# A change to a kernel

A Trainium2 kernel in raw Bass. Each change is traced through the code before it is run; then its result is given, and at the end why.

## The inputs

From the reference program:

~~~python
D_MODEL = 1024
BATCH = 1
SEQ = 1024
DEPTH = 1
DEC_BATCH = 1
DEC_SEQ = 32
PAST_LEN = 512
CHUNK = 64
N_META = 16
Q_BLOCK = 128
META_PAD = Q_BLOCK - N_META
RET_HEADS = 4
RET_QK_DIM = D_MODEL // 8
RET_V_DIM = D_MODEL // 4
RET_QK_W = RET_HEADS * RET_QK_DIM
RET_V_W = RET_HEADS * RET_V_DIM
FOX_HEADS = 8
FOX_DIM = D_MODEL // 8
FOX_W = FOX_HEADS * FOX_DIM
D_FF = 4 * D_MODEL
ROPE_BASE = 10000.0
EPS = 1e-6
NEG_INF = -1e30
IN_SIZES = (RET_QK_W, RET_QK_W, RET_V_W, RET_V_W, FOX_W, FOX_W, FOX_W, FOX_HEADS, D_MODEL, D_MODEL)
IN_W = 2 * RET_QK_W + 2 * RET_V_W + 3 * FOX_W + FOX_HEADS + 2 * D_MODEL
kernel_name = "hybrid_retention_fox_stream_step"
_drawn_inputs = setup_inputs
def setup_inputs(seed: int = 0) -> dict:
    key = jax.random.key(seed)
    ks = jax.random.split(key, 20)
    nrm = jax.random.normal
    x_prompt = nrm(ks[0], (BATCH, SEQ, D_MODEL), jnp.float32)
    x_sample = nrm(ks[1], (DEC_BATCH, DEC_SEQ, D_MODEL), jnp.float32)
    state_ret = 0.3 * nrm(ks[2], (DEPTH, DEC_BATCH, RET_HEADS, RET_QK_DIM, RET_V_DIM), jnp.float32)
    cache_fox_k = nrm(ks[3], (DEPTH, DEC_BATCH, PAST_LEN, FOX_HEADS, FOX_DIM), jnp.float32)
    cache_fox_v = nrm(ks[4], (DEPTH, DEC_BATCH, PAST_LEN, FOX_HEADS, FOX_DIM), jnp.float32)
    b_forget = jnp.linspace(1.0, 5.0, FOX_HEADS, dtype=jnp.float32)[None, :] + 0.1 * nrm(ks[5], (DEPTH, FOX_HEADS), jnp.float32)
    cache_fox_logf = jax.nn.log_sigmoid(
        b_forget[:, None, None, :] + 0.5 * nrm(ks[6], (DEPTH, DEC_BATCH, PAST_LEN, FOX_HEADS), jnp.float32))
    meta_tokens = nrm(ks[7], (N_META, D_MODEL), jnp.float32)
    norm1_g = 1.0 + 0.02 * nrm(ks[8], (DEPTH, D_MODEL), jnp.float32)
    w_in = nrm(ks[9], (DEPTH, D_MODEL, IN_W), jnp.float32) * D_MODEL ** -0.5
    q_norm_g = 1.0 + 0.02 * nrm(ks[10], (DEPTH, FOX_DIM), jnp.float32)
    k_norm_g = 1.0 + 0.02 * nrm(ks[11], (DEPTH, FOX_DIM), jnp.float32)
    ret_gn_g = 1.0 + 0.02 * nrm(ks[12], (DEPTH, RET_V_W), jnp.float32)
    w_ret_out = nrm(ks[13], (DEPTH, RET_V_W, D_MODEL), jnp.float32) * RET_V_W ** -0.5
    w_fox_out = nrm(ks[14], (DEPTH, FOX_W, D_MODEL), jnp.float32) * FOX_W ** -0.5
    w_o = nrm(ks[15], (DEPTH, D_MODEL, D_MODEL), jnp.float32) * D_MODEL ** -0.5
    norm2_g = 1.0 + 0.02 * nrm(ks[16], (DEPTH, D_MODEL), jnp.float32)
    w_ff1 = nrm(ks[17], (DEPTH, D_MODEL, D_FF), jnp.float32) * D_MODEL ** -0.5
    w_ff2 = nrm(ks[18], (DEPTH, D_FF, D_MODEL), jnp.float32) * D_FF ** -0.5
    return {"x_prompt": x_prompt, "x_sample": x_sample, "state_ret": state_ret,
            "cache_fox_k": cache_fox_k, "cache_fox_v": cache_fox_v, "cache_fox_logf": cache_fox_logf,
            "meta_tokens": meta_tokens, "norm1_g": norm1_g, "w_in": w_in, "b_forget": b_forget,
            "q_norm_g": q_norm_g, "k_norm_g": k_norm_g, "ret_gn_g": ret_gn_g,
            "w_ret_out": w_ret_out, "w_fox_out": w_fox_out, "w_o": w_o, "norm2_g": norm2_g,
            "w_ff1": w_ff1, "w_ff2": w_ff2}
def setup_inputs(seed=0):
    import zlib
    import numpy as np
    out = dict(_drawn_inputs(seed))
    spreads = {}
    factors = {'q_norm_g': 186.898, 'ret_gn_g': 22.17, 'norm2_g': 9.279}
    for name, (base, spread) in spreads.items():
        noise = np.random.default_rng([zlib.crc32(name.encode()), seed]).standard_normal(out[name].shape)
        drawn = base * np.exp(spread * noise) if base else spread * noise
        out[name] = __import__('jax').numpy.asarray(drawn.astype(out[name].dtype))
    for name, factor in factors.items():
        out[name] = (out[name] * factor).astype(out[name].dtype)
    return out
~~~

## The kernel

This version passes the check below. Parts that the changes do not touch are left out, as marked.

~~~python
from contextlib import ExitStack
import concourse.bass as bass
from concourse import mybir
F32 = mybir.dt.float32
F32R = mybir.dt.float32r
ALU = mybir.AluOpType
ACT = mybir.ActivationFunctionType
AX = mybir.AxisListType
P = 128
D = 1024
KC = D // P
SEQ = 1024
NT = SEQ // P
NS = 32
NM = 16
NPAST = 512
NC = NPAST // P
TOUT = SEQ + NS
TALL = TOUT + NM
# ... lines 20 to 30 left out
def hybrid_step(nc, x_prompt, x_sample, state_ret, cache_k, cache_v, cache_logf, meta, norm1_g, w_in,
# ... lines 32 to 65 left out
        return nc.dram_tensor(name, shape, dt, kind="Internal").ap()
    pq = dram("q_rows", (NM + SEQ, D))
    sq = dram("q_rows_sample", (NS, D))
    prv = dram("rv_rows", (NM + SEQ, D))
    srv = dram("rv_rows_sample", (NS, D))
    rot = dram("rotated", (8, P, TALL))
    gates = dram("gates", (3 * KC, P, TOUT))
    negc = dram("neg_cumsum", (2, FH, SEQ + NM + NPAST + NS), F32R)
    foxT = dram("fox_out_T", (KC, P, TOUT))
    retT = dram("ret_out_T", (KC, P, TOUT))
    hrow = dram("h_rows", (TOUT, D))
    xh = sb("act_hi", [P, KC, TPAD], F32R)
    xl = sb("act_lo", [P, KC, TPAD], F32R)
    raw = sb("w_raw", [P, 2, UNIT])
    wh = sb("w_hi", [P, 4, UNIT], F32R)
    wl = sb("w_lo", [P, 4, UNIT], F32R)
    ident = sb("ident", [P, P])
    identr = sb("ident_r", [P, P], F32R)
    maskf = sb("mask", [P, P])
    maskr = sb("mask_r", [P, P], F32R)
    onesr = sb("ones_r", [P, P], F32R)
    stat = sb("stat", [P, 8, 18])
    gnT = sb("gn_gain", [P, KC])
    mx = sb("neg_max", [P, 2])
    lsum = sb("row_sum", [P, 2])
    linv = sb("row_sum_inv", [P, 2])
    bfT = sb("b_forget_col", [FH, 1])
    def arena(sizes):
        with ExitStack() as s:
            return [sb(n, shape, dt, s) for n, shape, dt in sizes]
    xt, xn, g1, xsq = arena([("x_rows", [P, NQ, D], F32), ("xn_rows", [P, 2, D], F32), ("norm1_bc", [P, D], F32), ("x_squares", [P, 2, D], F32)])
    lfc, cosT, sinT, rows, gq, gk, cst, crow, lfr, nchl, junk, lf = arena([
        ("lf_tmp", [FH, 2, TALL], F32), ("cos", [P, TALL], F32), ("sin", [P, TALL], F32),
# ... lines 99 to 114 stand in the diff
        ("rv_rows_sb", [P, NT, RV], F32), ("rv_rows_m", [NM, RV], F32), ("rv_rows_s", [NS, RV], F32),
        ("y_raw", [P, NQ, RV], F32), ("bn_stats", [P, NQ, 8], F32), ("ret_gate_T", [P, 2, TOUT], F32),
        ("attention_end", [P, 312], F32), ("sample_state", [P, RV], F32), ("rqT", [P, TALL], F32),
        ("rkT", [P, TALL], F32), ("decay", [P, 264], F32)])
    _, _, _, araw0, _, mtmp, _, araw1 = arena([
        ("stage_kept2", [P, 2, TALL], F32), ("merged_T_kept", [P, KC, TOUT], F32), ("ret_state_kept", [P, RV], F32),
        ("ret_out_back0", [P, 3, TOUT], F32), ("x_again_kept", [P, 3008], F32), ("gated", [P, 2, 352], F32),
        ("kept", [P, 1504], F32), ("ret_out_back1", [P, 3, TOUT], F32)])
    hsb, hn, xrow, g2, hsq = arena([("h_sb", [P, NQ, D], F32), ("hn_rows", [P, 2, D], F32),
                               ("x_again", [P, 2, NQ, 256], F32), ("norm2_bc", [P, D], F32), ("h_squares", [P, 2, D], F32)])
    yT, hback, yout, uh, ul, relu, usq = arena([
        ("y_T", [P, KC, TOUT], F32), ("h_back", [P, 2, D], F32), ("y_rows", [P, 2, D], F32),
        ("u_hi", [P, 4, TOUT], F32R), ("u_lo", [P, 4, TOUT], F32R), ("relu", [P, 2, 352], F32), ("u", [P, 2, 352], F32)])
    pd = ctx.enter_context(nc.psum_tensor("ps_dense", [P, NB, 512], F32))
    pt = ctx.enter_context(nc.psum_tensor("ps_turn", [P, 2, 512], F32))
    ps = ctx.enter_context(nc.psum_tensor("ps_scores", [P, 3 * 512], F32))
    po = ctx.enter_context(nc.psum_tensor("ps_out", [P, 512], F32))
    w_in_s = [sem(f"w_landed{i}") for i in range(2)]
    w_hi_s = sem("w_hi_ready")
    w_lo_s = sem("w_lo_ready")
    mm_done = sem("dense_done")
    bank_free = sem("dense_read")
    const_in = sem("const_landed")
    const_ok = sem("const_ready")
    pad_ok = sem("pad_zeroed")
    x_in = [sem(f"x_landed{i}") for i in range(NQ)]
    dch = sem("dve_chain")
    a_ssq = sem("ssq_ready")
    a_root = sem("root_ready")
    v_norm = sem("rows_normed")
    t_done = [sem("turned0"), sem("turned1")]
    t_read = [sem("turn_read0"), sem("turn_read1")]
# ... lines 147 to 150 left out
    class At:
        def __init__(self, first, step=0, i=None):
            self.first, self.step, self.i = first, step, i
        def __add__(self, k):
            return At(self.first + k, self.step, self.i)
        def __sub__(self, k):
            return self + (-k)
        def mod(self, m):
            assert self.i is None or self.step % m == 0
            return self.first % m
        def times(self, m, plus=0):
            return At(self.first * m + plus, self.step * m, self.i).v
        def over(self, m):
            assert self.i is None or self.step % m == 0
            return At(self.first // m, self.step // m, self.i)
        @property
        def v(self):
            return self.first if self.i is None else self.i * self.step + self.first
    STRIPS = 16
# ... lines 170 to 173 left out
    U_RET, N_RET = U_FOX + 8, N_FOX + 24
    U_WO, N_WO = U_RET + 8, N_RET + 24
    U_MLP, N_MLP = U_WO + 8, N_WO + 4 * NQ
# ... lines 177 to 180 left out
    ST_STRIP = 48
    ST_TURN = ST_STRIP * STRIPS
    ST_GB = ST_TURN + 64 * FH
# ... lines 184 to 194 left out
    def split_lo(dve, u):
        dve.wait_ge(w_hi_s, (u + 1).v)
        nc.vector.tensor_tensor(wl[:, ring(u), :], raw[:, u.mod(2), :], wh[:, ring(u), :],
                                ALU.subtract).then_inc(w_lo_s, 1)
# ... lines 199 to 294 left out
    NKEY = SEQ + NM
    def turn_prologue(q):
        if q < 2:
            return [(qrow[:, 4 * q + x, :], x * P, P) for x in range(4)], [(qT[:, 512 * q:512 * q + 512], 0, 512)]
        if q < 4:
            z = q - 2
            return ([(krow[:, 4 * z + x, :], x * P, P) for x in range(4)],
                    [(kT[:, NM + 512 * z:NM + 512 * z + 512], 0, 512)])
        if q == 4:
            return ([(kcrow[:, 0, :], 0, P), (qsrow[:], P, NS), (kmrow[:], P + 32, NM), (ksrow[:], P + 64, NS)],
                    [(kcT[:, 0:P], 0, P), (qT[:, SEQ:TOUT], P, NS), (kT[:, 0:NM], P + 32, NM),
                     (kT[:, NKEY:NKEY + NS], P + 64, NS)])
        return [(kcrow[:, x + 1, :], x * P, P) for x in range(3)], [(kcT[:, P:], 0, 3 * P)]
    def prob_block(j, b):
        if j == NT:
            return b * P, (P if b < NC else NS)
        return (0, NM) if b == NT else (NM + b * P, P)
    def read_group(eng_copy, g):
# ... lines 313 to 317 left out
        if j == NT:
            eng_copy(pT[:, 0, 0:NS], pt[:, bank, 0:NS])
            eng_copy(pT[:, 1:NC, 0:NS], pt[:, bank, P:P + 3 * NS].rearrange("p (b w) -> p b w", b=3))
            return eng_copy(pT[0:NS, NC, 0:NS], pt[0:NS, bank, P + 3 * NS:P + 4 * NS])
        width = P
        full = [b for b in blocks if prob_block(j, b)[1] == P]
        if full:
            n = len(full)
            last = eng_copy(pT[:, full[0]:full[0] + n, 0:width],
                            pt[:, bank, 0:n * width].rearrange("p (b w) -> p b w", b=n))
        for x, b in enumerate(blocks):
            k = prob_block(j, b)[1]
            if k != P:
                last = eng_copy(pT[0:k, b, 0:width], pt[0:k, bank, x * width:x * width + width])
# ... lines 332 to 334 left out
    CH = [(TOUT, NM)] + [(i * P, P) for i in range(NT)] + [(SEQ, NS)]
# ... lines 336 to 346 left out
    stored = sem("stored")
# ... lines 348 to 364 left out
    def _(sp):
# ... lines 366 to 380 left out
        sp.dma_start(xt[NS:NS + NM, NT, :], meta).then_inc(x_in[NT], 16)
# ... lines 382 to 397 left out
        def load_qk(h):
            hc = bass.ds(h.times(P), P)
            for dst, src in ((qrow[:], pq[NM:, hc].rearrange("(i p) d -> p i d", p=P)), (qsrow[:], sq[:, hc]),
                             (krow[:], pk[NM:, hc].rearrange("(i p) d -> p i d", p=P)), (kmrow[:], pk[0:NM, hc]),
                             (ksrow[:], sk[:, hc]), (kcrow[:], ck[:, hc].rearrange("(i p) d -> p i d", p=P))):
                sp.dma_start(dst, src).then_inc(ld_qk, 16)
        def load_v(h):
            hc = bass.ds(h.times(P), P)
            for dst, src in ((vrow[:], pv[NM:, hc].rearrange("(i p) d -> p i d", p=P)), (vmrow[:], pv[0:NM, hc]),
                             (vsrow[:], sv[:, hc]), (vcrow[:], cv[:, hc].rearrange("(i p) d -> p i d", p=P))):
                sp.dma_start(dst, src).then_inc(ld_v, 16)
            row = negc[:, bass.ds(h.v, 1), :].rearrange("a b n -> a (b n)")
            sp.dma_start(ncr[0:2, :].bitcast(F32), row.bitcast(F32)).then_inc(ld_n, 16)
# ... lines 411 to 413 left out
        sp.wait_ge(stored, 8 * ST_STRIP)
# ... lines 415 to 418 left out
        sp.wait_ge(stored, 12 * ST_STRIP)
# ... lines 420 to 438 left out
        def load_gate(x, kind):
            sp.wait_ge(bank_free, N_FOX + 3 * (x - 1))
            sp.dma_start(stage[:, x % 2, 0:TOUT], gates[3 * (x % 8) + kind]).then_inc(g_in[x % 2], 16)
# ... lines 442 to 444 left out
        def load_ret_v(r):
            c = slice(r * RV, r * RV + RV)
            for dst, src in ((rvrow[:], prv[NM:, c].rearrange("(i p) d -> p i d", p=P)), (rvm[:], prv[0:NM, c]),
# ... lines 448 to 454 left out
        sp.wait_ge(stored, ST_TURN + 64 * 7)
# ... lines 456 to 461 left out
        sp.wait_ge(stored, ST_GB)
        load_ret_gate(0)
        for r in range(RH):
# ... lines 465 to 468 left out
            if r == 2:
                sp.wait_ge(stored, ST_RET)
# ... lines 471 to 489 left out
            if r == 1:
                sp.wait_ge(stored, ST_RET - 16)
# ... lines 492 to 501 left out
        def wo_units(s):
            for j in range(2):
                load_unit(sp, At(U_WO + 2 * s + j), wout[:, 4 * j:4 * j + 4, 256 * s:256 * s + 256])
# ... lines 505 to 517 left out
        wo_units(3)
        sp.wait_ge(bank_free, N_WO + 2 * NQ)
        load_x(3)
        with sp.Fori(0, 8) as g:
            for q in range(4):
                load_unit(sp, At(U_MLP + q, 8, g), wf1[:, :, bass.ds(g * 512 + q * P, P)])
            for q in range(4):
                load_unit(sp, At(U_MLP + 4 + q, 8, g), wf2[:, bass.ds(g * 4, 4), 256 * q:256 * q + 256])
        sp.wait_ge(h_st, 128)
        sp.wait_ge(a_lo, A_NORM2)
        def hload(i):
            n = P if i < NT else NS
            sp.dma_start(hback[0:n, i % 2, :], hrow[i * P:i * P + n, :]).then_inc(hb_in[i % 2], 16)
        hload(0)
        hload(1)
        for i in range(NQ):
            sp.wait_ge(y_rd, 2 * i + 2)
            n = P if i < NT else NS
            sp.dma_start(yp[i * P:i * P + P, :] if i < NT else ys, yout[0:n, i % 2, :]).then_inc(y_st[i % 2], 16)
            if i + 2 < NQ:
                hload(i + 2)
        sp.wait_ge(y_st[0], 16 * 5)
        sp.wait_ge(y_st[1], 16 * 4)
        sp.wait_ge(lf_st, 64)
        sp.wait_ge(stored, ST_RET)
        sp.wait_ge(r_sto, RH * 64)
    @block.gpsimd
    def _(pool):
        nc.gpsimd.memset(xt[:, NT, :], 0.0).then_inc(pad_ok, 1)
        def store_strip(s, prompt, sample, c, normed, n=None):
            if normed:
                pool.wait_ge(strip_ok, (s + 1).v)
            else:
                pool.wait_ge(bank_free, (n + NQ).v)
            src = rows[:, s.mod(2)]
            pool.dma_start(prompt[NM:, c].rearrange("(i p) d -> p i d", p=P), src[:, 0:NT, :]).then_inc(stored, 16)
            pool.dma_start(sample[:, c], src[0:NS, NT, :]).then_inc(stored, 16)
            pool.dma_start(prompt[0:NM, c], src[NS:NS + NM, NT, :]).then_inc(stored, 16)
            pool.wait_ge(stored, s.times(ST_STRIP, ST_STRIP))
        def store_logf():
            pool.wait_ge(nc_ok, 1)
            pool.dma_start(negc.rearrange("a h n -> h a n").bitcast(F32), nchl[:].bitcast(F32)).then_inc(lf_st, 16)
            pool.wait_ge(lf_r, 1)
            pool.dma_start(plf[NM:, :].rearrange("(i p) h -> p i h", p=P), lfr[:, 0:NT, :]).then_inc(lf_st, 16)
            pool.dma_start(slf, lfr[0:NS, NT, :]).then_inc(lf_st, 16)
            pool.dma_start(plf[0:NM, :], lfr[NS:NS + NM, NT, :]).then_inc(lf_st, 16)
            pool.wait_ge(lf_st, 64)
        store_logf()
        for s in range(4):
            store_strip(At(s), pq, sq, slice(256 * s, 256 * s + 256), True)
        for kind, (p_rows, s_rows) in ((1, (pk, sk)), (2, (pv, sv)), (3, (prv, srv))):
            with pool.Fori(0, 2) as i:
                for s in range(2):
                    store_strip(At(4 * kind + s, 2, i), p_rows, s_rows, bass.ds(i * 512 + 256 * s, 256), kind == 1,
                                At(N_STRIP + NQ * (4 * kind + s), 2 * NQ, i))
            if kind == 1:
                nc.gpsimd.memset(ncr[:].bitcast(F32), 0.0).then_inc(ncr_zero, 1)
        def row_of(x, h, m=1, k=0):
            return x[bass.ds(h.times(m, k), 1)].rearrange("a p n -> (a p) n")
        with pool.Fori(0, FH // 2) as i:
            for b in range(2):
                h = At(b, 2, i)
                pool.wait_ge(unit_v, h.times(1, 1))
                pool.dma_start(row_of(rot, h), stage[:, b, :]).then_inc(stored, 16)
                pool.wait_ge(stored, h.times(64, ST_TURN + 16))
                pool.wait_ge(bank_free, h.times(9, N_TURN + 6))
                pool.dma_start(row_of(gates, h, 3, 0), stage[:, 1 - b, 0:TOUT]).then_inc(stored, 16)
                pool.wait_ge(stored, h.times(64, ST_TURN + 32))
                pool.wait_ge(o_read, h.times(9, O0 + 9))
                pool.dma_start(row_of(foxT, h), fst[:]).then_inc(stored, 16)
                pool.wait_ge(stored, h.times(64, ST_TURN + 48))
                pool.wait_ge(bank_free, h.times(9, N_TURN + 9))
                pool.dma_start(row_of(gates, h, 3, 1), stage[:, b, 0:TOUT]).then_inc(stored, 16)
                pool.wait_ge(stored, h.times(64, ST_TURN + 64))
        nc.gpsimd.memset(yraw[:, NT, :], 0.0)
        nc.gpsimd.memset(bns[:, NT, :], 1.0).then_inc(yz_ok, 1)
        def ret_head(r, gb):
            def store_gb(q):
                pool.wait_ge(bank_free, r.times(12, N_GB + 3 * q + 3))
                pool.dma_start(row_of(gates, r, 12, 3 * q + 2), stage[:, q % 2, 0:TOUT]).then_inc(stored, 16)
                pool.wait_ge(stored, r.times(64, ST_GB + 16 * q + 16))
            if gb:
                store_gb(0)
                store_gb(1)
            pool.wait_ge(r_bd, r.times(NCH, NCH))
            pool.dma_start(row_of(pst, r), state[:]).then_inc(r_sto, 16)
            pool.dma_start(row_of(sst, r), s0s[:]).then_inc(r_sto, 16)
            pool.wait_ge(r_sto, r.times(64, 32))
            if gb:
                store_gb(2)
            pool.wait_ge(r_tr, r.times(5, 5))
            for e in range(2):
                pool.dma_start(row_of(retT, r, 2, e), rgT[:, e, :]).then_inc(r_sto, 16)
            pool.wait_ge(r_sto, r.times(64, 64))
            if gb:
                store_gb(3)
        for half in range(2):
            with pool.Fori(0, 2) as i:
                ret_head(At(2 * half, 1, i), half == 0)
        pool.wait_ge(a_lo, A_M)
        nc.gpsimd.memset(hsb[:, NT, :], 0.0).then_inc(hz_ok, 1)
        for s in range(4):
            c = slice(256 * s, 256 * s + 256)
            pool.wait_ge(bank_free, N_WO + NQ * (s + 1))
            pool.dma_start(hrow[0:SEQ, c].rearrange("(i p) d -> p i d", p=P), hsb[:, 0:NT, c]).then_inc(h_st, 16)
            pool.dma_start(hrow[SEQ:, c], hsb[0:NS, NT, c]).then_inc(h_st, 16)
            pool.wait_ge(h_st, 32 * (s + 1))
        pool.wait_ge(v_norm, 2 * NQ)
        nc.gpsimd.memset(yT[:], 0.0).then_inc(y_zero, 1)
    @block.tensor
# ... lines 628 to 634 stand in the diff
            turned_step(pe, At(j), 0, c, w)
        def strip(u, n):
            pe.wait_ge(w_lo_s, (u + 2).v)
            for i in range(NQ):
                strip_step(pe, n + i, u, i)
        def logf_turns():
            pe.wait_ge(small_in, 80)
            for c in range(NC):
                mm = nc.tensor.transpose(pt[0:FH, 0, c * P:c * P + P], crow[:, c, :], ident[:])
            mm.then_inc(t_done[0], 1)
            pe.wait_ge(lf_ok, 1)
            for i in range(NQ):
                w = P if i < NT else NS + NM
                mm = nc.tensor.transpose(pt[0:w, 1, FH * i:FH * i + FH], lf[:, i * P:i * P + w], ident[0:FH, 0:FH])
            mm.then_inc(t_done[1], 1)
        for s in range(4):
            strip(At(U_STRIP + 2 * s), At(N_STRIP + NQ * s))
            if s == 0:
                logf_turns()
        for kind in range(1, 4):
            with pe.Fori(0, 2) as i:
                for s in range(2):
                    strip(At(U_STRIP + 8 * kind + 2 * s, 4, i), At(N_STRIP + NQ * (4 * kind + s), 2 * NQ, i))
        T_READ0 = (1, 1)
        def tgroup(h, g):
            j, blocks, bank = GROUPS[g]
            pe.wait_ge(t_read[bank], h.times(PER_BANK[bank], T_READ0[bank] + nth(g)))
            if j < 0:
                for src, c, n in turn_prologue(blocks)[0]:
                    mm = nc.tensor.transpose(pt[:, bank, c:c + n], src, ident[0:n, 0:n])
            else:
                for x, b in enumerate(blocks):
                    c, k = prob_block(j, b)
                    m, o = (NS, P + (x - 1) * NS) if j == NT and x else (P, x * P)
                    mm = nc.tensor.transpose(pt[0:k, bank, o:o + m], prob[0:m, j % 2, c:c + k], ident[0:m, 0:m])
# ... lines 670 to 673 left out
        def scores(h, j):
# ... lines 675 to 678 left out
            if j < NT:
                n = NM + P * (j + 1)
                for a in range(0, n, 512):
                    b = min(n, a + 512)
                    d0 = max(a, n - P)
                    nc.tensor.matmul(ps[:, a:b], qT[:, j * P:j * P + P], kT[:, a:b], start=True, stop=False)
                    mm = nc.tensor.matmul(ps[:, a:b], onesr[:], ncr[:, a:b], start=False, stop=(d0 >= b))
                    if d0 < b:
                        mm = nc.tensor.matmul(ps[:, d0:b], identr[:], maskr[:, d0 - n + P:b - n + P], start=False, stop=True)
            else:
                q, o1 = qT[:, SEQ:TOUT], onesr[:, 0:NS].bitcast(F32)
                nr = ncr[:].bitcast(F32)
                nc.tensor.matmul(ps[0:NS, 0:512], q, kcT[:], start=True, stop=False)
                nc.tensor.matmul(ps[0:NS, 0:512], o1, nr[:, NKEY:NKEY + NPAST], start=False, stop=True)
                nc.tensor.matmul(ps[0:NS, 512:512 + NS], q, kT[:, NKEY:NKEY + NS], start=True, stop=False)
                nc.tensor.matmul(ps[0:NS, 512:512 + NS], o1, nr[:, NKEY + NPAST:], start=False, stop=False)
# ... lines 695 to 700 left out
        def weigh(h, j):
# ... lines 702 to 710 left out
            if j == NT:
                parts = [(b, vcrow[:, b, :], pT[:, b, 0:w]) for b in range(NC)] + [(NC, vsrow[:], pT[0:NS, NC, 0:w])]
            else:
                parts = [(b, vrow[:, b, :], pT[:, b, 0:w]) for b in range(j + 1)] + [(NT, vmrow[:], pT[0:NM, NT, 0:w])]
# ... lines 715 to 808 left out
        for s in range(4):
            u, n = At(U_WO + 2 * s), At(N_WO + NQ * s)
# ... lines 811 to 861 left out
    def _(act):
# ... lines 863 to 894 left out
        def logf_rows():
            act.wait_ge(t_done[1], NQ + 1)
            nc.scalar.copy(lfr[:, 0:NT, :], pt[:, 1, 0:NT * FH].rearrange("p (i h) -> p i h", h=FH)).then_inc(t_read[1], 1)
            nc.scalar.copy(lfr[0:NS + NM, NT, :], pt[0:NS + NM, 1, NT * FH:NQ * FH]).then_inc(lf_r, 1)
# ... lines 899 to 904 left out
                nc.scalar.activation(stat[:, 2, :], stat[:, 1, :], ACT.Sqrt).then_inc(a_root, 1)
            if squares:
                for i in range(NQ):
                    act.wait_ge(bank_free, (n + i + 1).v)
                    for e in range(2):
                        ins = nc.scalar.activation(junk[:, 2 * i + e, :], rows[:, s.mod(2), i, e * P:e * P + P], ACT.Square,
                                                   accum_out=stat[:, 0, 2 * i + e:2 * i + e + 1])
                ins.then_inc(ssq2, 1)
        strip(At(0), False, True)
        logf_rows()
        with act.Fori(0, 3) as i:
            for s in range(2):
                strip(At(1 + s, 2, i), True, True)
        strip(At(7), True, True)
        strip(At(8), True, False)
        strip(At(9), False, False)
        with act.Fori(0, 3) as i:
            for s in range(2):
                strip(At(10 + s, 2, i), False, False)
        def exps(h, j):
            act.wait_ge(m_done, h.times(9, j + 1))
            m, n = (P, NM + P * (j + 1)) if j < NT else (NS, NPAST + NS)
            nc.scalar.activation(prob[0:m, j % 2, 0:n], ps[0:m, 0:n], ACT.Exp, bias=mx[0:m, j % 2:j % 2 + 1],
                                 accum_out=lsum[0:m, j % 2:j % 2 + 1]).then_inc(e_done, 1)
        def reads(h, gs):
            for g in gs:
                if GROUPS[g][2] == 1:
                    act.wait_ge(t_done[1], h.times(PER_BANK[1], T_ATT[1] + nth(g) + 1))
                    read_group(lambda o, i_: nc.scalar.copy(o, i_), g).then_inc(t_read[1], 1)
        def turn_split(h, x):
            split_hi(act, At(U_TURN + 3 * h.first + x, 3 * h.step, h.i),
                     At(N_TURN + 9 * h.first + 3 * x - 6, 9 * h.step, h.i))
# ... lines 937 to 943 stand in the diff
                    reads(h, step_groups(j - 1))
                    if j in (1, 3, 5):
                        turn_split(h, {1: 2, 3: 3, 5: 4}[j])
                reads(h, step_groups(8))
        def open_gate(x, i=None, step=0):
            act.wait_ge(g_in[x % 2], At(16 * (x // 2 + 1), 8 * step, i).v)
            nc.scalar.activation(stage[:, x % 2, 0:TOUT], stage[:, x % 2, 0:TOUT], ACT.Sigmoid).then_inc(g_ok, 1)
        def ret_head(r, fox):
            def split(x):
                split_hi(act, At(U_GB + 4 * r.first + x, 4, r.i), At(N_GB + 12 * r.first + 3 * x - 6, 12, r.i))
            split(2)
            if fox:
                open_gate(0, r.i, 4)
                open_gate(1, r.i, 4)
            act.wait_ge(ld_s, r.times(48, 48))
            nc.scalar.activation(rgT[:], rgT[:], ACT.Silu).then_inc(r_g, 1)
            split(3)
            if fox:
                open_gate(2, r.i, 4)
            split(4)
            act.wait_ge(r_v, r.times(1, 1))
            nc.scalar.activation(stat[:, 2, 0:NQ], stat[:, 1, 0:NQ], ACT.Sqrt).then_inc(a_root, 1)
            if fox:
                open_gate(3, r.i, 4)
            split(5)
        with act.Fori(0, 2) as i:
            ret_head(At(0, 1, i), False)
        act.wait_ge(f_in, 16 * KC)
        for j in range(3):
            act.wait_ge(mm_done, N_FOX - 2 + j)
            resplit_hi(j, m_rows)
        with act.Fori(0, 2) as i:
# ... lines 976 to 989 left out
        for s in range(4):
            for j in range(2):
                split_hi(act, At(U_WO + 2 * s + 2 + j), At(N_WO + NQ * s))
# ... lines 993 to 1026 left out
    def _(dve):
# ... lines 1028 to 1050 left out
        for i in range(NQ):
            if i % 3 == 0:
                norm1_batch(i // 3)
            norm_row(i, xt, xn, g1, (0, 0))
            if i:
                turn_rows_dve(dve, i - 1, 0)
            if i == 3:
                split_lo(dve, At(0))
            if i == 6:
                forget_read(0)
                split_lo(dve, At(1))
                split_lo(dve, At(2))
        turn_rows_dve(dve, NQ - 1, 0)
        forget_read(1)
        forget_read(2)
        dve.wait_ge(bank_free, 3)
        nc.vector.scalar_tensor_tensor(lfc[:, 1, :], lf[:], -1.0, lf[:], ALU.mult, ALU.max).then_inc(lf_raw, 1)
        def logf_rest():
            dve.wait_ge(small_in, 80)
            dve.wait_ge(lf_e, 1)
            link(dve, nc.vector.memset(lfc[:, 0, :], 1.0), ch)
            nc.vector.scalar_tensor_tensor(lf[:], lf[:], 0.0, lfc[:, 1, :], ALU.min, ALU.subtract).then_inc(lf_ok, 1)
            dve.wait_ge(lf_ok, 1)
            one = lfc[:, 0, :]
            dve.wait_ge(t_done[0], NQ + 1)
            nc.vector.tensor_copy(cst[:, NKEY:NKEY + NPAST], pt[0:FH, 0, :]).then_inc(t_read[0], 1)
            dve.wait_ge(t_read[0], 1)
            nc.vector.tensor_tensor_scan(cst[:, 0:NM], one[:, 0:NM], lf[:, TOUT:TALL], 0.0, ALU.mult, ALU.add).then_inc(o_read, 1)
            dve.wait_ge(o_read, 1)
            link(dve, nc.vector.tensor_tensor_scan(cst[:, NM:NKEY], one[:, 0:SEQ], lf[:, 0:SEQ], cst[:, NM - 1:NM], ALU.mult, ALU.add), ch)
            link(dve, nc.vector.tensor_tensor_scan(cst[:, NKEY:NKEY + NPAST], one[:, 0:NPAST], cst[:, NKEY:NKEY + NPAST], 0.0, ALU.mult, ALU.add), ch)
            link(dve, nc.vector.tensor_tensor_scan(cst[:, NKEY + NPAST:], one[:, 0:NS], lf[:, SEQ:TOUT], cst[:, NKEY + NPAST - 1:NKEY + NPAST], ALU.mult, ALU.add), ch)
            link(dve, nc.vector.tensor_scalar(nchl[:, 0, :], cst[:], -1.0, None, ALU.mult), ch)
# ... lines 1084 to 1096 stand in the diff
                    dve.wait_ge(ssq2, s.v)
                    nc.vector.tensor_scalar(stat[:, 1, :], stat[:, 0, :], 1.0 / P, EPS, ALU.mult, ALU.add).then_inc(ssq_v, 1)
                if i == 1:
                    dve.wait_ge(a_root, (s + 3).v)
                    root_end(dve, 18, scale, ch)
                if 1 <= i <= 3:
                    for x in range(3 * i - 3, 3 * i):
                        for e in range(2):
                            r = rows[:, 1 - s.mod(2), x, e * P:e * P + P]
                            ins = nc.vector.scalar_tensor_tensor(r, r, stat[:, 5, 2 * x + e:2 * x + e + 1], gain[:], ALU.mult, ALU.mult)
                if i == 3:
                    ins.then_inc(strip_ok, 1)
        strip(At(0))
        logf_rest()
        for first, gain, scale in ((1, gq, SCALE), (5, gk, 1.0)):
            c0 = ch[0]
            with dve.Fori(0, 2) as i:
                ch[0] = At(c0.first, 10, i)
                for s in range(2):
                    strip(At(first + s, 2, i), gain, scale)
                assert ch[0].first == c0.first + 10
            ch[0] = At(c0.first + 20)
        strip(At(9))
        with dve.Fori(0, 3) as i:
            for s in range(2):
                strip(At(10 + s, 2, i))
        def maxes(h, j):
            dve.wait_ge(s_done, h.times(9, j + 1))
            m, n = (P, NM + P * (j + 1)) if j < NT else (NS, NPAST + NS)
            nc.vector.tensor_reduce(mx[0:m, j % 2:j % 2 + 1], ps[0:m, 0:n], AX.X, ALU.max, negate=True).then_inc(m_done, 1)
        def scale_probs(h, j):
            dve.wait_ge(e_done, h.times(9, E0 + j + 1))
            m, n = (P, NM + P * (j + 1)) if j < NT else (NS, NPAST + NS)
            link(dve, nc.vector.reciprocal(linv[0:m, j % 2:j % 2 + 1], lsum[0:m, j % 2:j % 2 + 1]), ch)
            nc.vector.tensor_scalar(prob[0:m, j % 2, 0:n], prob[0:m, j % 2, 0:n], linv[0:m, j % 2:j % 2 + 1], None,
                                    ALU.mult).then_inc(p_done, 1)
        def reads(h, gs):
            for g in gs:
                if GROUPS[g][2] == 0:
                    dve.wait_ge(t_done[0], h.times(PER_BANK[0], T_ATT[0] + nth(g) + 1))
                    read_group(lambda o, i_: nc.vector.tensor_copy(o, i_), g).then_inc(t_read[0], 1)
        def out_read(h, j):
            dve.wait_ge(o_done, h.times(9, j + 1))
            if j == 0:
                dve.wait_ge(stored, h.times(64, ST_TURN - 16))
            w = NS if j == NT else P
            nc.vector.tensor_copy(fst[:, j * P:j * P + w], po[:, 0:w]).then_inc(o_read, 1)
        def turn_split(h, x):
            split_lo(dve, At(U_TURN + 3 * h.first + x, 3 * h.step, h.i))
        def turn_read(h, t):
            x, j = t // 3, t % 3
            c, w = (T3 if x == 0 else O3)[j]
            n = At(N_TURN + 9 * h.first + t, 9 * h.step, h.i)
            slot = (h.first + x) % 2
            if j == 0:
                dve.wait_ge(stored, h.times(64, ST_TURN + (-32, 0, 16)[x]))
            dve.wait_ge(mm_done, (n + 1).v)
            z = pd[:, n.mod(NB), 0:w]
            if x:
                nc.vector.tensor_copy(stage[:, slot, c:c + w], z).then_inc(bank_free, 1)
                return
            tmp = rtmp[:, n.mod(2)]
            nc.vector.tensor_tensor(tmp[:, 0, 0:w], z, cosT[:, c:c + w], ALU.mult)
            nc.vector.tensor_tensor(tmp[0:64, 1, 0:w], z[64:P], sinT[64:P, c:c + w], ALU.mult)
            nc.vector.tensor_tensor(tmp[64:P, 1, 0:w], z[0:64], sinT[0:64, c:c + w], ALU.mult).then_inc(bank_free, 1)
            dve.wait_ge(bank_free, (n + 1).v)
# ... lines 1163 to 1169 stand in the diff
                h = At(b, 2, i)
# ... lines 1171 to 1177 stand in the diff
                    scale_probs(h, j - 1)
                    maxes(h, j)
                    if j in (2, 5, 8):
                        turn_read(h, {2: 3, 5: 5, 8: 7}[j])
                    reads(h, step_groups(j - 1))
                    if j in (1, 3, 6):
                        turn_read(h, {1: 2, 3: 4, 6: 6}[j])
                    out_read(h, j - 1)
                    if j in (1, 3, 5):
                        turn_split(h, {1: 2, 3: 3, 5: 4}[j])
                scale_probs(h, 8)
                reads(h, step_groups(8))
                turn_read(h, 8)
                out_read(h, 8)
        ch[0] = At(c0.first + 9 * FH)
        def ret_ad(r, c):
            c0_, m = CH[c]
            dve.wait_ge(r_a, r.times(NCH, c + 1))
            if c >= 2:
                dve.wait_ge(r_b, r.times(NCH, c - 1))
            kcol = D_COL + (C_KM if c == 0 else (C_KS if c == NCH - 1 else C_KP))
            if c:
                nc.vector.tensor_tensor(sTd[0:m, c % 2, 0:m], ps[0:m, 0:m], dec[0:m, 0:m], ALU.mult)
                nc.vector.tensor_tensor(qg[:, c % 2, 0:m], rqT[:, c0_:c0_ + m], dec[:, D_GQ:D_GQ + m], ALU.mult)
            nc.vector.tensor_scalar(kd[0:m, c % 2, :], pt[0:m, 0, 0:P], dec[0:m, kcol:kcol + 1], None, ALU.mult).then_inc(r_ad, 1)
        def ret_bd(r, c):
            c0_, m = CH[c]
            dve.wait_ge(r_b, r.times(NCH, c + 1))
            U = ps[:, 1024:1024 + RV]
            if c == 0:
                nc.vector.tensor_copy(state[:], U).then_inc(r_bd, 1)
                return
# ... lines 1210 to 1216 left out
        def gated(n, gate_count, slot, m, c, w, first):
            dve.wait_ge(g_ok, gate_count)
            dve.wait_ge(mm_done, (n + 1).v)
            z, gt = pd[:, n.mod(NB), 0:w], stage[:, slot, c:c + w]
# ... lines 1221 to 1226 left out
        def ret_head(r, fox):
            def read(t):
# ... lines 1229 to 1234 left out
                if t % 3 == 0:
                    dve.wait_ge(stored, r.times(64, ST_GB + 16 * (q - 1)))
                dve.wait_ge(mm_done, (n + 1).v)
                nc.vector.tensor_copy(stage[:, q % 2, c:c + w], pd[:, n.mod(NB), 0:w]).then_inc(bank_free, 1)
            def split(x):
                split_lo(dve, At(U_GB + 4 * r.first + x, 4, r.i))
# ... lines 1241 to 1271 left out
            for q, (e, tiles) in enumerate(RT_GROUPS):
# ... lines 1273 to 1278 left out
                else:
                    for ee in range(2):
                        ins = nc.vector.scalar_tensor_tensor(rgT[:, ee, SEQ:TOUT], pt[:, q % 2, P * ee:P * ee + NS],
                                                             gain(ee), rgT[:, ee, SEQ:TOUT], ALU.mult, ALU.mult)
                ins.then_inc(r_tr, 1)
                if q == 2:
                    read(9)
            split(5)
            if r.first == 1:
                resplit_lo(dve, 0, m_rows, A_NORM1)
            if r.first == 3:
                resplit_lo(dve, 0, ret_rows, A_FOX)
            read(10)
            if r.first == 1:
                resplit_lo(dve, 1, m_rows, A_NORM1)
            if r.first == 3:
                resplit_lo(dve, 1, ret_rows, A_FOX)
            read(11)
            dve.wait_ge(r_sto, r.times(64, 32))
        for r in range(RH):
            ret_head(At(r), r >= 2)
        resplit_lo(dve, 2, ret_rows, A_FOX)
        dve.wait_ge(r_sto, 64 * RH)
        for q in range(KC):
            split_lo(dve, At(U_RET + q + 2))
            for j, (c, w) in enumerate(O3):
                gated(At(N_RET + 3 * q + j), 9 + q, q % 2, mT[:, q, c:c + w], c, w, False)
                if q == KC - 1 and j < 2:
                    resplit_lo(dve, j, m_rows, A_RET)
        def norm2_batch(b):
            dve.wait_ge(a_ssq, NQ + 3 * b + 3)
            c = slice(3 * b, 3 * b + 3)
            nc.vector.tensor_scalar(stat[:, 1, c], stat[:, 0, c], 1.0 / D, EPS, ALU.mult, ALU.add).then_inc(r_v, 1)
            dve.wait_ge(a_root, 12 + RH + b)
            root_end(dve, 3, 1.0, ch, 3 * b)
        def norm2_row(i):
            norm_row(i, hsb, hn, g2, T_NORM2)
# ... lines 1316 to 1323 stand in the diff
            for i in range(NQ):
                n = At(N_WO + NQ * s + i)
                if s == 0 and i == 0:
                    dve.wait_ge(bank_free, N_WO)
                if s == 0 and i == 2:
                    resplit_lo(dve, 2, m_rows, A_RET)
                if s == 0 and i == NT:
                    dve.wait_ge(hz_ok, 1)
                dve.wait_ge(mm_done, (n + 1).v)
# ... lines 1333 to 1338 stand in the diff
                    norm2_row(i - 3)
                    if i >= 4:
                        norm2_split(i - 4)
        norm2_batch(2)
        for i in range(6, NQ):
            norm2_row(i)
            norm2_split(i - 1)
        norm2_split(NQ - 1)
        def mlp_group(g, tail):
            for q in range(4):
                split_lo(dve, At(U_MLP + q + 2, 8, g))
                for j, (c, w) in enumerate(O3):
                    n = At(N_MLP + 3 * q + j, G_N, g)
                    par = (3 * q + j) % 2
                    dve.wait_ge(u_relu, At(3 * q + j + 1, 12, g).v)
                    nc.vector.scalar_tensor_tensor(usq[:, par, 0:w], pd[:, n.mod(NB), 0:w], 0.0, relu[:, par, 0:w],
                                                   ALU.max, ALU.mult).then_inc(bank_free, 1)
                    dve.wait_ge(u_hi, At(3 * q + j + 1, 12, g).v)
                    nc.vector.tensor_tensor(ul[:, q, c:c + w], usq[:, par, 0:w], uh[:, q, c:c + w], ALU.subtract).then_inc(u_lo, 1)
            def accumulate(q, m, j, step):
                c, w = O3[j]
                n = At(N_MLP + 12 + step, G_N, g) if not tail else At(N_MLP + 7 * G_N + 12 + step)
                dve.wait_ge(mm_done, (n + 1).v)
                dve.wait_ge(bank_free, n.v)
                y = yT[:, 2 * q + m, c:c + w]
                nc.vector.tensor_tensor(y, y, pd[:, n.mod(NB), 0:w], ALU.add).then_inc(bank_free, 1)
            if tail:
                for q in range(2):
                    split_lo(dve, At(U_END - 2 + q))
                for j in range(3):
                    for q in range(4):
                        for m in range(2):
                            accumulate(q, m, j, 8 * j + 2 * q + m)
# ... lines 1372 to 1376 left out
            for q in range(4):
                split_lo(dve, At(U_MLP + 6 + q, 8, g))
# ... lines 1379 to 1401 left out
def shape_constants():
# ... lines 1403 to 1406 left out
    pos = np.concatenate([np.arange(SEQ), NPAST + np.arange(NS), np.arange(NM) - NM]).astype(f)
# ... lines 1408 to 1415 left out
    for h in range(RH):
# ... lines 1417 to 1421 left out
        decay[h, :, 2 * P + 1] = np.exp(lg * (NM - 1 - np.minimum(n, NM - 1))) * SCALE
# ... lines 1423 to 1443 left out
~~~

## The check

Each version is built for the chip and then run in the instruction-level simulator with its race detector on. The run must end, and the outputs must be finite and agree with the reference within bounds. A version can fail by a data race, a semaphore race, a deadlock, NaN or inf, wrong values, a read of memory that it has not written, or a refusal by the build. The simulator fills memory that was never written with NaN and refuses most reads of bytes that still belong to an earlier tile. The race detector takes semaphore waits and drains, with what follows from them, as order. Queue order serves between TensorE's matmuls and transposes, except in the row-tile case below; on another engine it does not order a compute instruction's write after an earlier compute instruction's read, whatever the distance. It also counts as data races, when nothing orders them, two engines on one PSUM bank and 32-partition quadrant, reads included; two matmuls from different row tiles of one tiling mode into one bank and quadrant; and two Pool instructions in which different Q7 cores both read or both write the same 16 partitions, the cores being counted from each operand's start partition. A wait on an engine's compute instruction covers its earlier compute instructions. Most reads of SBUF or PSUM bytes last written under another tensor's name are refused, padding included.

## Change 1, to the kernel above

~~~diff
--- before.py
+++ after.py
@@ -99,16 +99,16 @@
         ("strip_rows", [P, 2, NQ, 256], F32), ("gq_bc", [P, P], F32), ("gk_bc", [P, P], F32),
         ("cumsum", [FH, TALL + NPAST], F32), ("cache_lf_rows", [P, NC, FH], F32),
         ("logf_rows", [P, NQ, FH], F32), ("negc_hl", [FH, 2, SEQ + NM + NPAST + NS], F32R), ("row_squares", [P, 18, P], F32), ("logf_T", [FH, TALL], F32)])
-    (stage, _, _, prob, fst, rtmp, pT, ncr, qrow, qsrow, krow, kmrow, ksrow, kcrow, vrow, vmrow, vsrow, vcrow,
-     qT, kT, kcT) = arena([
+    (stage, _, _, prob, fst, pT, kcT, rtmp, ncr, qrow, qsrow, krow, kmrow, ksrow, kcrow, vrow, vmrow, vsrow, vcrow,
+     qT, kT) = arena([
         ("stage", [P, 2, TALL], F32), ("cos_kept", [P, TALL], F32), ("sin_kept", [P, TALL], F32),
-        ("probs", [P, 2, SEQ + NM], F32), ("fox_stage", [P, TOUT], F32), ("rot_tmp", [P, 2, 2, 360], F32),
-        ("probsT", [P, NT + 1, P], F32), ("negc_rows", [P, SEQ + NM + NPAST + NS], F32R),
+        ("probs", [P, 2, SEQ + NM], F32), ("fox_stage", [P, TOUT], F32), ("probsT", [P, NT + 1, P], F32),
+        ("fkcT", [P, NPAST], F32), ("rot_tmp", [P, 2, 2, 360], F32), ("negc_rows", [P, SEQ + NM + NPAST + NS], F32R),
         ("fq_rows", [P, NT, P], F32), ("fq_rows_s", [NS, P], F32), ("fk_rows", [P, NT, P], F32),
         ("fk_rows_m", [NM, P], F32), ("fk_rows_s", [NS, P], F32), ("fk_rows_c", [P, NC, P], F32),
         ("fv_rows", [P, NT, P], F32), ("fv_rows_m", [NM, P], F32), ("fv_rows_s", [NS, P], F32),
         ("fv_rows_c", [P, NC, P], F32),
-        ("fqT", [P, TOUT], F32), ("fkT", [P, SEQ + NM + NS], F32), ("fkcT", [P, NPAST], F32)])
+        ("fqT", [P, TOUT], F32), ("fkT", [P, SEQ + NM + NS], F32)])
     (_, mT, state, sTd, kd, qg, rvrow, rvm, rvs, yraw, bns, rgT, _, s0s, rqT, rkT, dec) = arena([
         ("stage_kept", [P, 2, TALL], F32), ("merged_T", [P, KC, TOUT], F32), ("ret_state", [P, RV], F32),
         ("scores_T", [P, 2, P], F32), ("k_decayed", [P, 2, P], F32), ("q_decayed", [P, 2, P], F32),
@@ -628,7 +628,7 @@
     def _(pe):
         pe.wait_ge(const_in, 48)
         for j, (c, w) in enumerate(T3):
-            for i in range(3 * j, 3 * j + 3):
+            for i in ((0, 1, 2, 3, 4), (5, 6, 7), (8,))[j]:
                 turn_rows_pe(pe, xn, i, 0, 0)
             pe.wait_ge(a_lo, 6 * j + 6)
             pe.wait_ge(w_lo_s, 1)
@@ -937,7 +937,9 @@
         with act.Fori(0, FH // 2) as i:
             for b in range(2):
                 h = At(b, 2, i)
-                reads(h, range(6))
+                reads(h, range(4))
+                act.wait_ge(stored, ST_TURN)
+                reads(h, range(4, 6))
                 exps(h, 0)
                 for j in range(1, 9):
                     exps(h, j)
@@ -1084,13 +1086,13 @@
             nc.vector.scalar_tensor_tensor(nchl[:, 1, :], cst[:], -1.0, nchl[:, 0, :], ALU.mult, ALU.subtract).then_inc(nc_ok, 1)
         def strip(s, gain=None, scale=None):
             u, n = At(U_STRIP + 2 * s.first, 2 * s.step, s.i), At(N_STRIP + NQ * s.first, NQ * s.step, s.i)
-            for j in range(2):
-                split_lo(dve, u + 2 + j)
             for i in range(NQ):
                 if i == 0:
                     wait(dve, stored, s.times(ST_STRIP, -ST_STRIP) if s.i is not None or s.first > 1 else 0)
                 dve.wait_ge(mm_done, (n + i + 1).v)
                 nc.vector.tensor_copy(rows[:, s.mod(2), i, :], pd[:, (n + i).mod(NB), 0:256]).then_inc(bank_free, 1)
+                if i in (4, 5):
+                    split_lo(dve, u + (i - 2))
                 if gain is None:
                     continue
                 if i == 0:
@@ -1163,7 +1165,6 @@
             ins = nc.vector.tensor_tensor(stage[:, slot, c:c + w], tmp[:, 0, 0:w], tmp[:, 1, 0:w], ALU.add)
             if j == 2:
                 ins.then_inc(unit_v, 1)
-        dve.wait_ge(stored, ST_TURN)
         c0 = ch[0]
         with dve.Fori(0, FH // 2) as i:
             for b in range(2):
@@ -1171,7 +1172,9 @@
                 ch[0] = At(c0.first + 9 * b, 18, i)
                 reads(h, range(3))
                 turn_read(h, 0)
-                reads(h, range(3, 6))
+                reads(h, range(3, 4))
+                dve.wait_ge(stored, ST_TURN)
+                reads(h, range(4, 6))
                 maxes(h, 0)
                 turn_read(h, 1)
                 for j in range(1, 9):
@@ -1316,8 +1319,6 @@
         def norm2_split(i):
             turn_rows_dve(dve, i, A_M)
         for s in range(4):
-            for j in range(2):
-                split_lo(dve, At(U_WO + 2 * s + 2 + j))
             dve.wait_ge(x2_in[s % 2], 32 * (s // 2 + 1))
             if s == 3:
                 dve.wait_ge(g2_in, 16)
@@ -1333,6 +1334,8 @@
                 m = P if i < NT else NS
                 nc.vector.tensor_tensor(hsb[0:m, i, 256 * s:256 * s + 256], pd[0:m, n.mod(NB), 0:256],
                                         xrow[0:m, s % 2, i, :], ALU.add).then_inc(bank_free, 1)
+                if i in ((1, 2) if s == 3 else (4, 5)):
+                    split_lo(dve, At(U_WO + 2 * s + (2 if i in (1, 4) else 3)))
                 if s == 3 and i >= 3:
                     if i in (3, 6):
                         norm2_batch(i // 3 - 1)
~~~

### Trace

1. Inventory.
- Arena hunk: `pT` and `kcT` move ahead of `rtmp`; `ncr` and all row buffers, `qT`, `kT` shift.
- PE prologue: turned rows per tile become 0-4, 5-7, 8; touches `pt`, `xn`, `v_norm`, `a_lo`.
- ACT fox: `reads(h, range(6))` is split, with `stored` >= `ST_TURN` before groups 4 and 5.
- DVE `strip`: two `split_lo` calls move behind copies 4 and 5; `w_lo_s`, `wl`, `raw`.
- DVE fox: the `ST_TURN` wait before the loop goes; a new one stands after `turn_read(h, 0)`.
- DVE WO: `split_lo` moves behind adds 4 and 5, or 1 and 2 for s = 3.

2. Bytes, old strip arena: lf_tmp 0-8576, cos/sin to 17152, `rows` 17152-35584 (slot 1 is 26368-35584), gq to 36096, gk to 36608, cumsum to 42944, cache_lf to 43072, logf_rows to 43360, negc_hl to 56032, row_squares to 65248, logf_T to 69536. New fox arena: stage 0-8576, probs 17152-25472, fox_stage to 29696, `pT` to 34304, `kcT` to 36352, `rtmp` to 42112, `ncr` to 48448, `qrow` to 52544, `qsrow` to 53056, `krow` to 57152, km/ks to 58176, `kcrow` to 60224, `vrow` to 64320, vm/vs to 65344, `vcrow` to 67392, `qT` to 71616, `kT` to 75904. The end is unchanged, since `kcT` ended there before. Space does not grow.

3. Do the shifted names hit live strip data? `ncr` covers the cumsum tail, cache_lf, logf_rows and the start of negc_hl. Pool clears it after `pool.wait_ge(lf_st, 64)` and `nc_ok`, so those readers are done. `krow` and `kcrow` cover row_squares; they load behind `sp.wait_ge(stored, 8 * ST_STRIP)`, which needs `strip_ok` 8, which needs `ssq2`. `vcrow` and `qT` cover logf_T; its PE and DVE readers precede `lf_r` and `nc_ok`, then `stored`. `rtmp` covers the gk tail and cumsum, both last read before strip stores that DVE later waits for. These close.

4. `kcT` and `pT` lie on `rows` slot 1, the source of strip 15's stores. `turn_prologue` writes only `qT`/`kT` for q = 0..3 and writes `kcT` only for 4 and 5. ACT and DVE each wait for 768 before groups 4 and 5, provided `GROUPS` numbers the prologue in order (the table is left out). `prob` is written by `exps` after that wait, and `fst` after DVE's wait. The bytes are covered.

5. PE prologue: can the new order block? Rows 3 and 4 need DVE's `norm_row(3)` and `norm_row(4)`, which need rows 1 and 2 turned. Then tile 0 needs `a_lo` 6 and `w_lo_s` 1, given by `split_lo(dve, At(0))` at i = 3. At i = 6 DVE first calls `turn_rows_dve(dve, 5, 0)`; PE turns row 5 after tile 0 with no wait on forget_read(0). Row 7 needs DVE i = 7, reached after forget_read(0), whose matmul is issued. Row 8 follows. No cycle in the printed lines; ACT's order here is left out.

6. `strip`: for s the calls are `u + 2` at i = 4 and `u + 3` at i = 5, before `continue`, so both kinds of strip run them. PE's next strip waits `(u + 2).v`, met by these. DVE at i = 1 waits `a_root` before the splits; ACT's hi split of u+3 uses the raw slot freed by u+1, already split in the previous strip, so no circle appears. `ch` does not count splits. Last strip, 15: splits of the turn units still run.

7. WO: s = 0 gives U_WO+2 and +3 at i = 4, 5; s = 3 gives +8 and +9 at i = 1, 2. `load_x(3)` stands after `wo_units(3)`, whose raw slots need units +4 and +5 split, done at s = 1. MLP units need +6 and +7, split at s = 2. Nothing blocks.

8. What did the removed `dve.wait_ge(stored, ST_TURN)` cover besides bytes? At h = 0, `turn_read(h, 0)` has x = 0, j = 0, so it runs `dve.wait_ge(stored, h.times(64, ST_TURN + (-32, 0, 16)[x]))`: 768 - 32 = 736. Earlier this came after 768 had been observed and was settled. Now it is DVE's first look at `stored` since strip 15's wait for 14 * 48 = 672.

9. Who supplies 736? Strip 14 ends at 720 behind Pool's wait. Then `store_strip` for s = 15 issues three DMAs, each `.then_inc(stored, 16)`, with no wait between them; Pool waits only at 768. All three are in flight from 720. The Trainium skill's DMA page says that completions are not FIFO, and that engine increments of two DMAs sharing a semaphore mix, so an intermediate count names no DMA. The 736 can be met by the prompt store, the sample store, the meta store, or parts of each.

10. Is DVE ordered behind those stores by another path? It waits `t_done[0]` for groups 0 and 2; PE's transposes rest on `ld_qk` after 384. Then it waits `mm_done`. Printed SP waits up to there are 384 and 576. Nothing printed carries 768 to DVE. The stage bytes 0-8576 are harmless, yet the wait itself can be met by different increments. `out_read`'s 752 at h = 0 comes after the new 768 wait and is settled. For h >= 1, 768 - 32 + 64h follows a chain of single stores with waits between, so only h = 0 is exposed.

11. Retention arena: stage 8576, `mT` to 42368, state to 43392, sTd, kd, qg to 46464, `rvrow` 46464-54656. `ncr` formerly ended at 46400, and now reaches 48448, under `rvrow`. SP waits `ST_TURN + 64 * 7`, then lines are left out before `ST_GB`. If `load_ret_v(0)` is issued there, it writes over `ncr` while head 7's scores read it, columns 1088 onward at j = NT. The deciding lines are left out; this is a possible data race, met later. Pool's clears in `yraw` and `bns` and the load of `rgT` follow Pool's last head wait or `ST_GB`.

12. Weighing: the first fault met is the 736 wait of head 0, standing on printed lines. The `ncr`/`rvrow` overlap is second, and depends on unseen lines. The forecast is that the race detector reports a semaphore race on `stored`.

Verdict before the run: it fails with a semaphore race (chance of passing: 20 in 100).

### Result

The version failed with a semaphore race.

~~~text
SemaphoreRace: DVE (I-12726) waits for semaphore $141 stored >= 736, which can be met by Pool (I-792) (incremented it to 688), Pool (I-795) (incremented it to 704), Pool (I-796) (incremented it to 720), Pool (I-809) (incremented it to 736) and also by Pool (I-792) (incremented it to 688), Pool (I-795) (incremented it to 704), Pool (I-796) (incremented it to 720), Pool (I-815) (incremented it to 768): on hardware the wait may pass after either.
~~~

## Trying a fix

Steps 8 to 10 found this fault: DVE's `stored` >= 736 is `ST_TURN` - 32 at head 0. Pool's I-809 and I-815, unseparated stores of strip 15, can each supply the 16 above 720. Head 0 needs no such wait; later heads need the previous head's second store, so that wait belongs at each head's end.

~~~diff
--- before.py
+++ after.py
@@ -1151,5 +1151,5 @@
             n = At(N_TURN + 9 * h.first + t, 9 * h.step, h.i)
             slot = (h.first + x) % 2
-            if j == 0:
+            if j == 0 and x:
                 dve.wait_ge(stored, h.times(64, ST_TURN + (-32, 0, 16)[x]))
             dve.wait_ge(mm_done, (n + 1).v)
@@ -1193,4 +1193,5 @@
                 turn_read(h, 8)
                 out_read(h, 8)
+                dve.wait_ge(stored, h.times(64, ST_TURN + 32))
         ch[0] = At(c0.first + 9 * FH)
         def ret_ad(r, c):
~~~

The 736 wait disappears. At each head's end the count `ST_TURN + 32 + 64h` is reached by single stores with Pool waits between them, and needs only `turn_read` 0 to 5, so it neither races nor blocks. Head 0's early turn then stays ahead of 768, on stage and `rtmp` bytes whose old readers are ordered. The main risk is the `ncr` and `rvrow` overlap of step 11, which rests on left-out loads and may show next. Chance of passing: 57 in 100.

The patched version failed with a data race.

~~~text
RaceCondition: Single-core race (core 0)
READ(negc_rows) without proper synchronization with prior op WRITE(rv_rows_sb) that updates ret_v_landed to 16, but this READ only waited on ret_v_landed >= 0. The prior op is SDMA packets on HWDGE queue of SP (qSPDynamicHW) engines 0,1,2,3,4,5,6,7,8,9,10,11,12,13,14,15 (#171 on engine 0).
Prior Instruction I-387 :  SP DMACopy wait:S[scores_done]>=64 out=[dt.float32@rv_rows_sb_set:[[2048, 128], [256, 8], [1, 256]]] in=[dt.float32@rv_rows_set+16384:[[1024, 128], [131072, 8], [1, 256]]] queue=qSPDynamicHW mode=Copy oob_is_err=True cce_op=AluOpType.bypass single_packet=False ant_dge_precooked=True  update:S[ret_v_landed]+=16
[cut]
~~~

### A second try, on top of the first

The semaphore race is gone; the overlap foreseen in step 11 now shows. SP's I-387 waits `scores_done` >= 64, head 7's first scores (7 * 9 + 1), then writes `rv_rows_sb`, 46464-54656. The change puts `ncr` at 42112-48448, which later scores of head 7 still read; before it ended at 46400. The text is cut before the reader. From 46464 to 56704 only the query and key rows, already turned, may lie under the `rv` loads. With `ncr` at 36352-42688, `vmrow` and `vcrow` fill to 45248, query and key rows reach 57024, and `rtmp` follows to 62784. `rtmp` thus avoids `rows` slot 1 and the `rv` rows, and the end stays 75904. Swapping only `ncr` and `rtmp` would leave `rtmp` under `rvrow`.

~~~diff
--- before.py
+++ after.py
@@ -100,13 +100,13 @@
         ("cumsum", [FH, TALL + NPAST], F32), ("cache_lf_rows", [P, NC, FH], F32),
         ("logf_rows", [P, NQ, FH], F32), ("negc_hl", [FH, 2, SEQ + NM + NPAST + NS], F32R), ("row_squares", [P, 18, P], F32), ("logf_T", [FH, TALL], F32)])
-    (stage, _, _, prob, fst, pT, kcT, rtmp, ncr, qrow, qsrow, krow, kmrow, ksrow, kcrow, vrow, vmrow, vsrow, vcrow,
+    (stage, _, _, prob, fst, pT, kcT, ncr, vmrow, vcrow, qrow, qsrow, krow, kmrow, ksrow, kcrow, rtmp, vrow, vsrow,
      qT, kT) = arena([
         ("stage", [P, 2, TALL], F32), ("cos_kept", [P, TALL], F32), ("sin_kept", [P, TALL], F32),
         ("probs", [P, 2, SEQ + NM], F32), ("fox_stage", [P, TOUT], F32), ("probsT", [P, NT + 1, P], F32),
-        ("fkcT", [P, NPAST], F32), ("rot_tmp", [P, 2, 2, 360], F32), ("negc_rows", [P, SEQ + NM + NPAST + NS], F32R),
+        ("fkcT", [P, NPAST], F32), ("negc_rows", [P, SEQ + NM + NPAST + NS], F32R),
+        ("fv_rows_m", [NM, P], F32), ("fv_rows_c", [P, NC, P], F32),
         ("fq_rows", [P, NT, P], F32), ("fq_rows_s", [NS, P], F32), ("fk_rows", [P, NT, P], F32),
         ("fk_rows_m", [NM, P], F32), ("fk_rows_s", [NS, P], F32), ("fk_rows_c", [P, NC, P], F32),
-        ("fv_rows", [P, NT, P], F32), ("fv_rows_m", [NM, P], F32), ("fv_rows_s", [NS, P], F32),
-        ("fv_rows_c", [P, NC, P], F32),
+        ("rot_tmp", [P, 2, 2, 360], F32), ("fv_rows", [P, NT, P], F32), ("fv_rows_s", [NS, P], F32),
         ("fqT", [P, TOUT], F32), ("fkT", [P, SEQ + NM + NS], F32)])
     (_, mT, state, sTd, kd, qg, rvrow, rvm, rvs, yraw, bns, rgT, _, s0s, rqT, rkT, dec) = arena([
~~~

The `rv` rows now cover only rows that head 7 has turned before its first scores. `ncr` reaches down over the gain `gk`, but Pool clears it after `strip_ok` 8, behind the last read of that gain. `rtmp` lies on row squares that `ssq2` settles, and the retention state over `vcrow` follows `o_done`. Space is unchanged. Left-out loads into the moved `v` rows, likely behind 576 stored, are the remaining risk, with any later fault still hidden. Chance of passing: 77 in 100.

The patched version passed the check.

The run confirms that the layout and the end-of-head wait pass together; the patched version was not run on a chip. The patch cures both faults and keeps every part of the change. It adds a little order: DVE waits at each head's end rather than at the next `turn_read(h, 0)`, and after the last head no such turn follows. `rvm` follows `rvrow` in the printed tuple of `load_ret_v`; that `rvs`, up to 56704, does too is a guess at left-out lines.

## Why change 1 failed

A wait for at least a count must not be reachable by different sets of increments, as the message says: it races with an increment that it does not count when its engine has not already been shown that increment, the increment can stand in for a counted one, and it is ordered neither after the wait nor after the increments that it counts. In the kernel before the change, `dve.wait_ge(stored, ST_TURN)` before the loop had already shown DVE the settled total, so head 0's smaller wait said nothing new.

The DMA page says that increments sharing a semaphore mix, so a chip may pass the wait early. No bytes suffer from this first fault: at head 0 the wait guards `stage`, bytes 0-8576, while strip 15 stores from `rows`, and the bytes on `rows` are guarded by the later wait for `ST_TURN`. Only the checker objects to it.

The second fault has another rule: a buffer of one phase may be loaded over a buffer of the phase before only behind the last read of those bytes. Head 7's first scores do not settle its last ones, at j = NT, which read `ncr` from column 1040 on and so the columns from 1088 on that lie under `rvrow`. Before the change the layout kept `ncr` below `rvrow`, so this early load needed no later wait.

The trace in hindsight. The forecast was right. Steps 8 and 9 decided it. The result settles the doubt in step 10 whether another path carried 768 to DVE: none did.

Steps 4 and 10 rested on the left-out `GROUPS`, and step 5 on ACT's unseen order. Step 11's second fault rested on left-out SP lines when the trace was written; the run of the first try showed it as a data race.

To carry over. When a wait for a semaphore's settled total is removed or moved later, recheck every smaller wait on that semaphore that it preceded: unless its engine has already been shown them, increments that it does not count and that can stand in for counted ones must be ordered after the wait or after the increments that it counts. Several DMAs may be in flight together when the wait counts all of them. When buffers are moved in an arena, recheck them against the next phase's early loads as well as the last phase's late reads.
